# A change to a kernel

A Trainium2 kernel in raw Bass. Each change is traced through the code before it is run; then its result is given, and at the end why.

## The inputs

From the reference program:

~~~python
D_MODEL = 1024
BATCH = 1
SEQ = 512
DEPTH = 1
CHUNK = 64
Q_BLOCK = 128
PLE_DIM = 256
D_MIX = D_MODEL
D_ATTN = D_MIX // 2
D_CONV = D_MIX - D_ATTN
N_HEADS_A = 4
HEAD_DIM_V = D_ATTN // N_HEADS_A
HEAD_DIM_QK = HEAD_DIM_V // 2
CONV_WIDTH = 3
N_IN_PARTS = 8
D_IN = 4 * D_ATTN + 4 * D_CONV
EPS = 1e-6
SUBLN_EPS = 1e-5
N_META = 16
MLA_HEADS = 8
MLA_Q_RANK = 384
MLA_KV_RANK = 256
MLA_NOPE = 128
MLA_ROPE = 64
MLA_V = 128
ROPE_HALF = MLA_ROPE // 2
ROPE_THETA = 10000.0
GLA_HEADS = 4
GLA_DK = D_MODEL // 2
GLA_DV = D_MODEL
GLA_HK = GLA_DK // GLA_HEADS
GLA_HV = GLA_DV // GLA_HEADS
GLA_GATE_RANK = 16
GLA_TAU = 16.0
GLA_CHUNK = 16
PEER_HEADS = 8
PEER_NKEYS = 128
PEER_EXPERTS = PEER_NKEYS * PEER_NKEYS
PEER_QDIM = 256
PEER_HALF = PEER_QDIM // 2
PEER_TOPK = 16
PEER_BLOCK = 16
SPLITS = (MLA_Q_RANK, MLA_KV_RANK, MLA_ROPE, GLA_DK, GLA_DK, GLA_DV, GLA_GATE_RANK, GLA_DV, D_MODEL, D_MODEL)
_drawn_inputs = setup_inputs
def setup_inputs(seed=0):
    out = dict(first_inputs(seed))
    for name, value in second_inputs(seed + 1).items():
        if name != "x":
            out[name + "_2"] = value
    return out
def setup_inputs(seed=0):
    import zlib
    import numpy as np
    out = dict(_drawn_inputs(seed))
    spreads = {}
    factors = {'lambda_k1': 2.709,
     'lambda_q2': 2.903,
     'subln_gain': 3.712,
     'post_norm_gain': 2.822,
     'ple_norm_gain': 4.058,
     'norm_mix_2': 3.971,
     'mla_q_norm_2': 8.0,
     'mla_kv_norm_2': 8.0,
     'qn_nope_2': 8.0,
     'qn_pe_2': 8.0,
     'kn_nope_2': 8.0,
     'kn_pe_2': 8.0,
     'gla_b_a_2': 3.8,
     'gla_norm_2': 22.13,
     'norm_ffn_2': 25.768}
    for name, (base, spread) in spreads.items():
        noise = np.random.default_rng([zlib.crc32(name.encode()), seed]).standard_normal(out[name].shape)
        drawn = base * np.exp(spread * noise) if base else spread * noise
        out[name] = __import__('jax').numpy.asarray(drawn.astype(out[name].dtype))
    for name, factor in factors.items():
        out[name] = (out[name] * factor).astype(out[name].dtype)
    return out
~~~

## The kernel

This version passes the check below. Parts that the changes do not touch are left out, as marked.

~~~python
from contextlib import ExitStack
import numpy as np
import concourse.bass as bass
from concourse import mybir
F32 = mybir.dt.float32
BF16 = mybir.dt.bfloat16
F32R = mybir.dt.float32r
U32 = mybir.dt.uint32
ALU = mybir.AluOpType
ACT = mybir.ActivationFunctionType
AX_X = mybir.AxisListType.X
P = 128
D = 1024
KD = D // P
T = 512
TT = T // P
META = 16
TM = T + META
# ... lines 19 to 25 left out
HM = 8
ROPE = 64
# ... lines 28 to 38 left out
HALF = 64
# ... lines 40 to 42 left out
TWO = 128
KEPT = (1 + (1 - 4 / TWO) ** 0.5) / 2
TWO_SUM = 1 / TWO + (1 - KEPT) ** 2
# ... lines 46 to 52 stand in the diff
VSLOTS, CSLOTS = 6, 4
def quads_of(g):
    n = g - BEFORE
# ... lines 56 to 72 left out
VEC = {}
_at = 0
for _name, _n in (("pre", 8), ("mix", 8), ("subln", 1), ("conv", 12), ("post", 8), ("ple", 8), ("qnorm", 3),
                  ("kvnorm", 2), ("qn", 1), ("kn", 1), ("qp", 1), ("kp", 1), ("ba", 4), ("gnorm", 2),
# ... lines 77 to 79 left out
NVEC = _at
FRONT = ("q0", "k0", "v0", "q1", "k1", "v1", "c0", "u0", "c1", "u1", "zc0", "zc1", "b0", "b1", "za0", "za1")
WEIGHTS = ([(name, 8, 256, True) for name in FRONT]
# ... lines 83 to 90 stand in the diff
           + [(f"gg{m}", 8, 256, True) for m in range(4)]
           + [(f"{g}{m}", 8, 256, True) for m in range(4) for g in ("tb", "ob")]
           + [(f"w2{m}", 8, 256, True) for m in range(4)] + [(f"pq{m}", 8, 256, True) for m in range(HP)])
# ... lines 94 to 97 left out
WN = {w[0]: n for n, w in enumerate(WEIGHTS)}
WAT = {}
_at = 0
for _name, _k, _n, _ in WEIGHTS:
    WAT[_name] = _at
    _at += _k * _n
SPLIT = [w[0] for w in WEIGHTS if w[3]]
# ... lines 105 to 112 left out
VALUES_AT = {4: 0, 5: 1, 6: 2}
# ... lines 114 to 118 left out
HALF_M = TM // 2
MF = slice(T - HALF_M, T + HALF_M)
# ... lines 121 to 191 left out
def last_job(name):
# ... lines 193 to 196 left out
    last = {"gq": (1,), "gv": (TT,)}.get(name[:-1], ())
    return (name[:-1], int(name[-1]), *last)
NORMS = ([("n1", D, True), ("sl0", 128, False), ("sl1", 128, False), ("post", D, True), ("ple", D, True),
# ... lines 200 to 203 left out
NORM = {n[0]: k for k, n in enumerate(NORMS)}
# ... lines 205 to 208 left out
def build(nc, A):
    ctx = ExitStack()
    with ctx:
        def sb(name, shape, dt=F32):
            return ctx.enter_context(nc.sbuf_tensor(name, shape, dt))
        def sem(name):
            return ctx.enter_context(nc.semaphore(name))
# ... lines 216 to 219 left out
        wring, wparts = both("wring", [P, (NW + NU) * WSLOT])
# ... lines 221 to 227 left out
        AREA = 25600
        area, area_parts = both("area", [P, AREA])
# ... lines 230 to 233 left out
        def V(name, i=0):
            at, _ = VEC[name]
            return vec[:, at + i:at + i + 1]
        def view(start, *dims):
            n = int(np.prod(dims))
            assert start + n <= AREA, (start, dims)
            flat = area[:, start:start + n]
            if len(dims) == 1:
                return flat
            if len(dims) == 2:
                return flat.rearrange("p (a b) -> p a b", a=dims[0])
            return flat.rearrange("p (a b c) -> p a b c", a=dims[0], b=dims[1])
        def blocks(start, width=T):
# ... lines 247 to 277 left out
        kn = view(6144, HM, TM)
        mv = view(10368, TT, 1024)
        mvm = view(14464, 1024)
        ya = qn
        cq = view(15488, 3, T)
        ckv = view(17024, 2, TM)
        mpt = rt[:, :, :].rearrange("p a b -> p (a b)")[:, 0:TT * T].rearrange("p (i b t) -> p i b t", i=TT, b=TT)
        mptm = view(19584, T)
# ... lines 286 to 292 stand in the diff
        gvm = view(20352, 1024)
        oT = view(9280, KD, T)
        la = view(13376, TM)
# ... lines 296 to 311 left out
        at = 10240
# ... lines 313 to 368 left out
        part_rounded = sem("part_rounded")
# ... lines 370 to 384 left out
        normed = sem("normed")
# ... lines 386 to 388 left out
        stats_ready = sem("stats_ready")
        exp_done = sem("exp_done")
        probs_ready = sem("probs_ready")
# ... lines 392 to 397 stand in the diff
        cumulated = sem("cumulated")
        level_diff = sem("level_diff")
        level_exp = sem("level_exp")
# ... lines 401 to 423 left out
        u_in = [sem(f"u_in{i}") for i in range(len(USLOT))]
# ... lines 425 to 441 left out
        def pair(key):
            n = JOB[key] % NPAIR
            return ps[:, 2 * n:2 * n + 2, :]
        def flat(key):
            return pair(key).rearrange("p a b -> p (a b)")
# ... lines 447 to 450 left out
        def fills(ins, key):
            ins.then_inc(filled[JOB[key] % NPAIR], 1)
        def empties(ins, key):
            ins.then_inc(emptied[JOB[key] % NPAIR], 1)
        def slot(ring, index, name):
            _, k, n, _ = WEIGHTS[WN[name]]
# ... lines 457 to 464 stand in the diff
        def part_job(name):
            return {"qn": "uqn", "qp": "uqp", "kn": "kn"}[name[0:2]], int(name[2:])
        part_sq = [sqbuf[:, 1056:2112], sqbuf[:, 0:1056], sqbuf[:, 2112:3168], sqbuf[:, 3168:4224]]
        part_rt = [rt[:, 0, :], rt[:, 1, :], view(21376, 1056), view(22432, 1056)]
        def norm_sq(name):
            if name in PARTS:
                return part_sq[PARTS.index(name) % 4]
            k = NORM[name]
# ... lines 473 to 477 left out
        def _(sp):
# ... lines 479 to 516 left out
            def load_u(t):
                if t >= len(USLOT):
                    sp.wait_ge(pre_done, t - len(USLOT) + 1)
                sp.dma_start(u_raw[t % len(USLOT)], A["uT"][t, :, :]).then_inc(u_in[t % len(USLOT)], 16)
# ... lines 521 to 597 left out
        def _(pe):
            def claim(key):
                if JOB[key] >= NPAIR:
                    n = JOB[key] - NPAIR
                    pe.wait_ge(emptied[n % NPAIR], n // NPAIR + 1)
            def arrived(name):
                g = WN[name]
                pe.wait_ge(w_in[g % NW], 16 * (g // NW + 1))
            def pieces(width):
                return ((0, 0, HALF_M), (HALF_M, HALF_M, HALF_M)) if width == TM else ((0, 0, T),)
            def project(key, name, tiles, src, k_tiles, width=T):
                claim(key)
                arrived(name)
                out = flat(key)
                w = W(name)
                base = MF.start if width == TM else 0
                for a, m in enumerate(tiles):
                    for at, src_at, n in pieces(width):
                        c = base + a * 512 + at
                        for k in range(k_tiles):
                            mm = pe.matmul(out[:, c:c + n], w[:, k, m * P:(m + 1) * P],
                                           src[:, k, src_at:src_at + n], start=(k == 0), stop=(k == k_tiles - 1))
                fills(mm, key)
            def split_arrived(name):
                pe.wait_ge(weights_split, SPLIT.index(name) + 1)
                return W_parts(name)
            def two(out, a_parts, b_parts, first, last):
                (a_up, a_rest), (b_up, b_rest) = a_parts, b_parts
                pe.matmul(out, a_up, b_up, start=first, stop=False)
                return pe.matmul(out, a_rest, b_rest, start=False, stop=last)
            def h_parts(k, a, n):
                return h_upper[:, k, a:a + n], h_lower[:, k, a:a + n]
            def project_h(key, width=T, ready=None, tiles=None):
                name = f"{key[0]}{key[1]}"
                claim(key)
                up, low = split_arrived(name)
                out = flat(key)
                if tiles is None:
                    tiles = range(max(1, WEIGHTS[WN[name]][2] // P))
                for m in tiles:
                    for at, _, n in pieces(width):
                        for k in range(KD):
                            if ready is not None and m == 0 and at == 0:
                                pe.wait_ge(h_ready, ready + k + 1)
                            d = slice(m * P, (m + 1) * P)
                            c = (m - tiles[0]) * 512 + at + (MF.start if width == TM else 0)
                            mm = two(out[:, c:c + n], (up[:, k, d], low[:, k, d]),
                                       h_parts(k, at, n), k == 0, k == KD - 1)
                fills(mm, key)
            def project_parts(key, parts, turn, order=range(KD), first=None):
                claim(key)
                up, low = split_arrived(f"{key[0]}{key[1]}")
                for m in range(2):
                    d = slice(m * P, (m + 1) * P)
                    for n, k in enumerate(order):
                        if (key[1] == 0 if first is None else first) and m == 0 and n % 2 == 0:
                            pe.wait_ge(pair_split, 4 * turn + n // 2 + 1)
# ... lines 655 to 660 stand in the diff
                up, low = split_arrived(name)
                for a, t in enumerate(tiles):
                    n = P if t < TT else META
                    for k in range(KD):
# ... lines 665 to 684 stand in the diff
                claim(key)
                pe.wait_ge(squared, squared_count(name))
                sq = norm_sq(name)
                out = flat(key)
                base = MF.start if width == TM else 0
                for a, starts in enumerate(groups):
                    for at, src_at, w in pieces(width):
                        o = base + a * 512 + at
                        for n, c in enumerate(starts):
                            mm = pe.matmul(out[:, o:o + w], ones[rows, :], sq[rows, c + src_at:c + src_at + w],
                                           start=(n == 0), stop=(n == len(starts) - 1))
                fills(mm, key)
            def big_sums(name, width=T, pairs=range(4)):
# ... lines 698 to 700 left out
                sq = norm_sq(name)[:, 0:KD * width].rearrange("p (k t) -> p k t", k=KD)
                for m in pairs:
                    if name in ADDED:
                        pe.wait_ge(pair_added, 4 * ADDED.index(name) + m + 1)
                    else:
                        pe.wait_ge(squares, 4 * BIG.index(name) + m + 1)
# ... lines 707 to 717 left out
            def first_query(m):
# ... lines 719 to 726 left out
                up, low = W_parts("q0")
# ... lines 728 to 734 left out
            def first_key():
                key = ("k", 0)
                claim(key)
                up, low = split_arrived("k0")
# ... lines 739 to 744 left out
            def first_value():
                key = ("v", 0)
                claim(key)
                up, low = split_arrived("v0")
# ... lines 749 to 816 left out
            def mix_out(m, a, ks):
# ... lines 818 to 820 left out
                up, low = split_arrived(f"wo{m}")
# ... lines 822 to 852 left out
            def latent_query(c, pairs):
# ... lines 854 to 856 left out
                up, low = split_arrived(f"cq{c}")
# ... lines 858 to 871 left out
            project_h(("ckv", 0), TM, ready=KD)
            sums("cq", ones, [[0, T, 2 * T]])
            project_h(("ckv", 1), TM)
            project_h(("kpe", 0), TM)
            sums("ckv", ones, [[0, TM]], TM)
            def rotate_key():
                claim(("rot", "kpe"))
                pe.wait_ge(normed, NORM["kpe"] + 1)
                rotated = flat(("rot", "kpe"))[:, MF]
                for at in (0, HALF_M):
                    mm = pe.matmul(rotated[:, at:at + HALF_M], C("rot")[LATE, :], kp[LATE, at:at + HALF_M],
                                   start=True, stop=True)
                fills(mm, ("rot", "kpe"))
# ... lines 885 to 899 stand in the diff
                    sums(name, ones, [[0], [T]])
                elif kind == "qp":
                    sums(name, heads64, [[0], [T]])
                else:
                    sums(name, ones, [[0]], TM)
            def rotate_queries(m):
                key = ("rot", m)
                claim(key)
                pe.wait_ge(normed, NORM[f"qp{m}"] + 1)
                for a in range(2):
                    mm = pe.matmul(pair(key)[:, a, :], C("rot"), qp[:, 2 * m + a, :], start=True, stop=True)
                fills(mm, key)
            for g, names in enumerate(PART_GROUPS):
# ... lines 913 to 919 left out
                if g == 1:
                    rotate_key()
                if g == ROTATE_AT:
# ... lines 923 to 933 stand in the diff
                claim(key)
                if i == 0:
                    pe.wait_ge(normed, NORM[f"kn{h}"] + 1)
# ... lines 937 to 940 left out
                nk = META + (i + 1) * P
                for at, n in ((0, HALF_M), (HALF_M, HALF_M)) if nk == TM else ((0, nk),):
                    pe.matmul(out[:, at:at + n], qn[:, h, i * P:(i + 1) * P], kn[:, h, at:at + n], start=True, stop=False)
                    mm = pe.matmul(out[:, at:at + n], qp[:, h // 2, i * P:(i + 1) * P], kp_wide[h % 2][:, at:at + n],
                                   start=False, stop=True)
                fills(mm, key)
# ... lines 947 to 997 left out
            def gate_quarter(h, q):
# ... lines 999 to 1002 left out
                up, low = split_arrived(f"ta{h}") if q == 0 else W_parts(f"ta{h}")
# ... lines 1004 to 1092 left out
            def mixed_out(m, a, ks):
# ... lines 1094 to 1096 left out
                up, low = split_arrived(f"w2{m}")
# ... lines 1098 to 1116 left out
            def raw_query(h, pairs):
# ... lines 1118 to 1120 left out
                up, low = split_arrived(f"pq{h}")
# ... lines 1122 to 1151 left out
            def hidden(out, t):
                first, rest = u_two[t % len(USLOT)]
# ... lines 1154 to 1218 left out
        def _(act):
# ... lines 1220 to 1228 left out
            def round_w(i):
                name = SPLIT[i]
                g = WN[name]
# ... lines 1232 to 1241 stand in the diff
            def square(name, dst, src):
                k = NORM[name]
                back = 1 if (NORMS[k][2] or NORMS[k - 1][2]) else 2
                if k >= back:
                    when_filled(act, ("ss", NORMS[k - back][0]))
                act.activation(dst, src, ACT.Square).then_inc(squared, 1)
            def root(name, width, eps="eps"):
                k = NORM[name]
                if k >= 2:
                    act.wait_ge(normed, k - 1)
                when_filled(act, ("ss", name))
                r = rt[:, k % 2, 0:width]
                src = flat(("ss", name))[:, MF if width == TM and name != "mix" else slice(0, width)]
# ... lines 1255 to 1257 left out
            def square_two(name, m, src, width=T, scale=1.0):
# ... lines 1259 to 1261 left out
                dst = sqbuf[:, 0:KD * width].rearrange("p (k t) -> p k t", k=KD)[:, 2 * m:2 * m + 2, :]
                act.activation(dst, src, ACT.Square, scale=scale).then_inc(squares, 1)
# ... lines 1264 to 1268 left out
            for m in range(4):
# ... lines 1270 to 1273 left out
                act.activation(W_parts("q0")[0][:, k, :], W("q0")[:, k, :], ACT.Copy, scale=GAIN).then_inc(first_up, 1)
# ... lines 1275 to 1282 left out
            def round_h(turn, name, width, between={}):
                for k in range(KD):
                    if k < KD - 1:
                        act.wait_ge(norm_part, (KD - 1) * turn + k + 1)
                    else:
                        act.wait_ge(normed, NORM[name] + 1)
# ... lines 1289 to 1390 left out
            round_h(1, "mix", TM, {3: SPLIT.index("ckv0"), 6: SPLIT.index("ckv1")})
            when_filled(act, ("ss", "mix"))
            when_emptied(act, ("cq", 0))
            act.activation(sqbuf[:, 0:2 * T].rearrange("p (a b) -> p a b", a=2), cq[:, 0:2, :], ACT.Square)
            when_emptied(act, ("cq", 1))
            square("cq", sqbuf[:, 2 * T:3 * T], cq[:, 2, :])
            def copy_tm(key, dst, rows=slice(0, P)):
                when_filled(act, key)
                act.activation(dst[rows, 0:META], flat(key)[rows, MF.start + T:MF.stop], ACT.Copy, scale=SCALE)
                empties(act.activation(dst[rows, META:TM], flat(key)[rows, MF.start:MF.start + T], ACT.Copy, scale=SCALE),
                        key)
# ... lines 1402 to 1407 stand in the diff
            when_filled(act, ("kpe", 0))
            act.activation(gaT[0:16, :], flat(("kpe", 0))[0:16, MF], ACT.Copy, scale=SCALE)
# ... lines 1410 to 1417 stand in the diff
                n = PARTS.index(name)
# ... lines 1419 to 1427 stand in the diff
                    n = PARTS.index(name)
                    key = ("ss", name)
                    width = TM if name[0:2] == "kn" else 1024
                    act.wait_ge(normed, NORM[PARTS[n - 4] if n >= 4 else "kpe"] + 1)
                    when_filled(act, key)
                    src = flat(key)[:, MF] if width == TM else flat(key)
                    empties(act.activation(part_rt[n % 4][:, 0:width], src, ACT.Ln, bias=V("eps"),
                                           scale=1.0 / NORMS[NORM[name]][1]), key)
                for name in names:
                    n = PARTS.index(name)
# ... lines 1438 to 1448 stand in the diff
            def exps_m(u):
                h, i = UNITS_M[u]
                n = (i + 1) * P + META
# ... lines 1452 to 1455 left out
                empties(act.activation(mp[:, u % 3, 0:n], unit_scores(u), ACT.Exp, bias=st[:, 1:2],
# ... lines 1457 to 1459 left out
            def copy_gv(g, t):
                key = ("gv", g, t)
                cols = slice(256 * g, 256 * g + 256)
                if t < TT:
                    copy_out(key, gv[:, t, cols], flat(key)[:, 0:256], scale=SCALE)
                else:
                    copy_out(key, gvm[0:META, cols], flat(key)[0:META, 0:256], scale=SCALE)
# ... lines 1467 to 1472 stand in the diff
                key = ("MT", u)
                when_filled(act, key)
                act.activation(mptm[0:META, i * P:(i + 1) * P], flat(key)[0:META, 512:640], ACT.Copy)
                empties(act.activation(mpt[:, i, 0:i + 1, :], flat(key)[:, 0:(i + 1) * P].rearrange(
                    "p (b t) -> p b t", b=i + 1), ACT.Copy), key)
                if u + 2 < len(UNITS_M):
                    exps_m(u + 2)
                if u in SIDE_M:
                    key = SIDE_M[u]
                    g, m = key[0:2]
                    if g == "gq":
                        copy_out(key, gq[:, 2 * m + key[2], :], flat(key)[:, 0:T], scale=SCALE * HK ** -0.5)
# ... lines 1485 to 1599 left out
            def round_u(t):
                act.wait_ge(u_in[t % len(USLOT)], 16 * (t // len(USLOT) + 1))
# ... lines 1602 to 1615 left out
            def gelu(g, j):
# ... lines 1617 to 1619 left out
                act.activation(hid_out[g % 2][:, j, :], ps[:, j, :], ACT.Gelu, scale=float(SCALE)).then_inc(gelu_done, 1)
# ... lines 1621 to 1633 left out
            def round_coefs(n):
                act.wait_ge(coef_mult, n + 1)
                act.activation(c_two[n % CSLOTS][0], coef[n % CSLOTS], ACT.Copy).then_inc(coef_rounded, 1)
# ... lines 1637 to 1649 left out
            act.activation(w_hi, entT[:, 2, :], ACT.Copy).then_inc(gates_rounded, 1)
            act.activation(iota_ps, C("iota"), ACT.Copy).then_inc(places_copied, 1)
# ... lines 1652 to 1677 left out
        def _(dve):
# ... lines 1679 to 1683 left out
            def inverse(name, width):
                dve.wait_ge(rooted, NORM[name] + 1)
                return rt[:, NORM[name] % 2, 0:width]
            def scale_by(dst, src, gain, r, last=None):
                ins = dve.scalar_tensor_tensor(dst, src, gain, r, ALU.mult, ALU.mult)
                if last:
                    ins.then_inc(normed, 1)
            def big_norm(name, gain, dst, src, width=T):
# ... lines 1692 to 1694 left out
                dve.wait_ge(normed, NORM[name] + 1)
# ... lines 1696 to 1699 left out
            def gain(m, src, name, dst):
# ... lines 1701 to 1703 left out
            def split_gained(turn, m, parts, src):
                dve.wait_ge(gained_up, 4 * turn + m + 1)
                x = slice(2 * m, 2 * m + 2)
                dve.scalar_tensor_tensor(parts[1][:, x, :], parts[0][:, x, :], float(SCALE - 1), src[:, x, :], ALU.mult,
                                         ALU.subtract).then_inc(gained_low, 1)
# ... lines 1709 to 1717 left out
            def add_squares(name, m, width=T):
                sq = sqbuf[:, 0:KD * width].rearrange("p (k t) -> p k t", k=KD)
                dve.wait_ge(squares, 4 * BIG.index(name) + m + 1)
                dve.tensor_tensor(sq[:, 2 * m, :], sq[:, 2 * m, :], sq[:, 2 * m + 1, :], ALU.add).then_inc(pair_added, 1)
            def split_norm(turn, name, gain, width, between={}):
                r = inverse(name, width)
                def lower(k):
                    dve.wait_ge(h_rounded_k, KD * turn + k + 1)
                    dve.scalar_tensor_tensor(h_lower[:, k, 0:width], h_upper[:, k, 0:width], float(SCALE - 1),
                                             normed_x[:, k, 0:width], ALU.mult, ALU.subtract).then_inc(h_ready, 1)
                for k in range(KD):
                    ins = dve.scalar_tensor_tensor(normed_x[:, k, 0:width], resid[:, k, 0:width], V(gain, k), r,
                                                   ALU.mult, ALU.mult)
                    ins.then_inc(norm_part if k < KD - 1 else normed, 1)
# ... lines 1732 to 1742 left out
            def stats_a(u):
# ... lines 1744 to 1748 left out
                for m in range(2):
                    ins = dve.scalar_tensor_tensor(probs[:, u % 3, m, 0:nk], C("dist", T - nk, T), -SLOPES[h] / SCALE_A,
# ... lines 1751 to 1767 left out
            def split_pair(n, parts, k, src):
                dve.wait_ge(pair_rounded, n + 1)
                dve.scalar_tensor_tensor(parts[1][:, k:k + 2, :], parts[0][:, k:k + 2, :], float(SCALE - 1),
                                         src[:, k:k + 2, :], ALU.mult, ALU.subtract).then_inc(pair_split, 1)
            def conv_part(m):
                for a in (2 * m, 2 * m + 1):
                    dst = mixin[:, 4 + a, :]
# ... lines 1775 to 1781 left out
            def gate_heads(n):
                mx = mixin[:, 2 * n:2 * n + 2, :]
                dve.wait_ge(normed, NORM[f"sl{n}"] + 1)
# ... lines 1785 to 1848 left out
            def scale_latent(c):
                r = rt[:, NORM["mix"] % 2, 0:T]
                when_filled(dve, ("cq", c))
                if c == 0:
                    ins = dve.scalar_tensor_tensor(cq[:, 0:2, :], pair(("cq", 0)), float(SCALE),
                                                   r.unsqueeze(1).to_broadcast([P, 2, T]), ALU.mult, ALU.mult)
                else:
                    ins = dve.scalar_tensor_tensor(cq[:, 2, :], flat(("cq", 1))[:, 0:T], float(SCALE), r, ALU.mult,
                                                   ALU.mult)
                empties(ins, ("cq", c))
            split_norm(1, "mix", "mix", TM, {3: lambda: scale_latent(0), 6: lambda: scale_latent(1)})
# ... lines 1860 to 1872 stand in the diff
                when_filled(dve, key)
                empties(dve.tensor_tensor(tmp, turned, sin, ALU.mult), key)
                link(dve.tensor_tensor(dst, dst, cos, ALU.mult))
                when_emptied(dve, key)
                dve.tensor_tensor(dst, dst, tmp, ALU.add).then_inc(roped, 1)
            def part(name):
                kind, m = name[0:2], int(name[2:])
                key = part_job(name)
                r = part_rt[PARTS.index(name) % 4]
                if kind == "kn":
                    return kn[:, m, :], flat(key)[:, MF], r[:, 0:TM]
                return ((qn if kind == "qn" else qp)[:, 2 * m:2 * m + 2, :], pair(key),
                        r[:, 0:1024].rearrange("p (a b) -> p a b", a=2))
# ... lines 1886 to 1901 stand in the diff
                    dve.wait_ge(rooted, NORM[name] + 1)
                    when_emptied(dve, part_job(name))
                    scale_by(dst, dst, V(name[0:2]), r, True)
            for g, names in enumerate(PART_GROUPS):
                if g in VALUES_AT:
                    copy_values(VALUES_AT[g])
# ... lines 1908 to 1912 left out
                if g == 0:
                    rope(0, ("rot", "kpe"), kp[LATE, :], flat(("rot", "kpe"))[LATE, MF], C("cos")[LATE, :],
# ... lines 1915 to 1946 left out
            def level_difference(h, n):
# ... lines 1948 to 1950 left out
                dve.tensor_tensor(wl[n % 2].rearrange("p (b x) -> p b x", x=2 * s), b, mid,
                                  ALU.subtract).then_inc(level_diff, 1)
# ... lines 1953 to 1955 left out
            def choose(h, n):
                key = ("lev", h, n)
                when_filled(dve, key)
                src = flat(key)[:, 0:T].rearrange("p (c t) -> p c t", c=TT)
# ... lines 1960 to 1980 left out
            for h in range(HG):
                for n in range(1, 8):
# ... lines 1983 to 1993 left out
                    if n == 5:
                        dve.wait_ge(decays, h + 1)
                        dve.tensor_tensor(qb, qb, gq[:, h, :], ALU.mult).then_inc(qb_ready, 1)
# ... lines 1997 to 2001 left out
                dve.tensor_tensor(kl[0][:, T:TM], b[:, TM - 1:TM].to_broadcast([P, META]), b[:, T:TM],
                                  ALU.subtract).then_inc(kd_diff, 1)
# ... lines 2004 to 2017 left out
                for c in range(1, TT):
                    ins = dve.scalar_tensor_tensor(state[:, c, :], state[:, c - 1, :], dec[:, c - 1:c],
# ... lines 2020 to 2027 left out
            dve.wait_ge(normed, NORM[f"g{HG - 1}"] + 1)
# ... lines 2029 to 2061 left out
            for k in range(KD):
                ins = dve.scalar_tensor_tensor(hs[:, k, :], xs[:, k, :], V("ffn", k), r, ALU.mult, ALU.mult)
# ... lines 2064 to 2092 left out
            for h in range(HP):
# ... lines 2094 to 2098 left out
                for lo, hi, at, n in ((0, 4, 0, TOPK), (4, TOPK, CA, 4)):
                    ins = dve.tensor_tensor(cand[:, :, at:at + (hi - lo) * n].rearrange("p t (a b) -> p t a b", b=n),
# ... lines 2101 to 2105 left out
                ins = dve.tensor_tensor(ent[:, :, 2, heads], best, best[:, :, 0:1].to_broadcast([P, TT, TOPK]),
# ... lines 2107 to 2132 left out
            for t in range(TT):
                e3 = ent[:, t, 2, :].rearrange("p (h k) -> p h k", h=HP)
                ins = dve.tensor_tensor(e3, e3, bsum[:, t, :].unsqueeze(2).to_broadcast([P, HP, TOPK]), ALU.mult)
            ins.then_inc(entries, 1)
            def one_hots(n):
                q = n % 4
                tokens = slice(4 * n, 4 * n + 4)
# ... lines 2140 to 2147 left out
            def add_quad(n):
# ... lines 2149 to 2151 left out
                dst = stage[:, piece % 2, :].rearrange("p (j t) -> p t j", t=HALF)
                dve.wait_ge(spread, n + 1)
                dve.tensor_copy(dst[:, 4 * i:4 * i + 4, :], spread_out(n)).then_inc(copied, 1)
            def split_v(n):
                dve.wait_ge(v_rounded, n + 1)
                first, rest = [m.rearrange("p j d -> p (j d)") for m in v_two[n % VSLOTS]]
                dve.scalar_tensor_tensor(rest, first, KEPT * TWO, v_raw[n % VSLOTS], ALU.mult, ALU.subtract
                                         ).then_inc(v_split, 1)
            def multiply_coefs(n):
# ... lines 2161 to 2163 left out
                for j in range(2):
                    c = coef[n % CSLOTS][:, j * T:(j + 1) * T].rearrange("p (n t) -> p n t", t=HALF)
                    ins = dve.tensor_tensor(c, c, gslot[g % 2][:, :, 2 * (n % 2) + j, :], ALU.mult)
                ins.then_inc(coef_mult, 1)
            def split_coefs(n):
                dve.wait_ge(coef_rounded, n + 1)
                first, rest = c_two[n % CSLOTS]
# ... lines 2171 to 2174 left out
            dve.tensor_tensor(w_lo, entT[:, 2, :], w_hi, ALU.subtract).then_inc(gates_split, 1)
# ... lines 2176 to 2198 left out
                dve.scalar_tensor_tensor(x, ps[:, m, :], 1.0 / TWO_SUM, x, ALU.mult, ALU.add).then_inc(added, 1)
        @block.gpsimd
        def _(pool):
# ... lines 2202 to 2214 stand in the diff
                for m in range(4):
                    k = slice(2 * m, 2 * m + 2)
                    pool.wait_ge(first_up, m + 1)
                    pool.wait_ge(w_first[m], 16)
                    ins = nc.gpsimd.tensor_tensor(rest[:, k, :], up[:, k, :], W("q0")[:, k, :], ALU.subtract)
                    ins.then_inc(first_low if m < 3 else weights_split, 1)
            lower_first()
            for i in range(1, len(SPLIT) - 2):
# ... lines 2223 to 2230 left out
            def split_u(t):
                pool.wait_ge(u_rounded, t + 1)
                first, rest = u_two[t % len(USLOT)]
                for a in range(0, 1024, PIECE):
                    ins = nc.gpsimd.tensor_tensor(rest[:, a:a + PIECE], first[:, a:a + PIECE],
# ... lines 2236 to 2267 left out
def tables():
    c = np.zeros((P, NCONST), np.float32)
    def put(name, m):
        at, n = CONST[name]
# ... lines 2272 to 2277 left out
    for m in range(P):
        low = m % ROPE < ROPE // 2
# ... lines 2280 to 2283 left out
    at = T - P + r[:, None]
# ... lines 2285 to 2294 left out
    half = ROPE // 2
# ... lines 2296 to 2301 left out
def kernel(**inputs):
# ... lines 2303 to 2312 left out
        at, n = VEC[name]
# ... lines 2314 to 2334 left out
    def cut(name, m, width=256):
# ... lines 2336 to 2339 left out
    at = 0
    two = {}
    for g, n in (("cq", 384), ("ckv", 256), ("kpe", 64), ("gq", 512), ("gk", 512), ("gv", 1024), ("ga", 16),
                 ("gg", 1024), ("ta", 1024), ("tb", 1024)):
        two[g] = w2[:, at:at + n]
# ... lines 2345 to 2372 left out
    A, ins = {}, {}
# ... lines 2374 to 2383 left out
~~~

## The check

Each version is built for the chip and then run in the instruction-level simulator with its race detector on. The run must end, and the outputs must be finite and agree with the reference within bounds. A version can fail by a data race, a semaphore race, a deadlock, NaN or inf, wrong values, a read of memory that it has not written, or a refusal by the build. The simulator fills memory that was never written with NaN and refuses most reads of bytes that still belong to an earlier tile. The race detector takes semaphore waits and drains, with what follows from them, as order. Queue order serves between TensorE's matmuls and transposes, except in the row-tile case below; on another engine it does not order a compute instruction's write after an earlier compute instruction's read, whatever the distance. It also counts as data races, when nothing orders them, two engines on one PSUM bank and 32-partition quadrant, reads included; two matmuls from different row tiles of one tiling mode into one bank and quadrant; and two Pool instructions in which different Q7 cores both read or both write the same 16 partitions, the cores being counted from each operand's start partition. A wait on an engine's compute instruction covers its earlier compute instructions. Most reads of SBUF or PSUM bytes last written under another tensor's name are refused, padding included.

## Change 1, to the kernel above

~~~diff
--- before.py
+++ after.py
@@ -46,7 +46,7 @@
 SCALE = 128
 GAIN = (SCALE - 1) / SCALE
 TILES = EG * GROUPS
-USLOT = (1, 2, 3, 5, 0, 4)
+USLOT = (1, 2, 3, 4, 0, 5)
 STORES = 4
 LEAD = 3
 HALVES = 2 * GROUPS
@@ -83,8 +83,8 @@
            + [(f"wo{m}", 8, 256, True) for m in range(4)] + [("ple", 2, 1024, False)]
            + [(f"pg{m}", 8, 256, True) for m in range(4)]
            + [("cq0", 8, 256, True), ("cq1", 8, 128, True), ("ckv0", 8, 128, True), ("ckv1", 8, 128, True),
-              ("kpe0", 8, 128, True), ("uqn0", 3, 512, False), ("uqn1", 3, 512, False), ("uqp", 3, 512, False),
-              ("ukv0", 2, 1024, False), ("ukv1", 2, 1024, False), ("gq0", 8, 256, True), ("gq1", 8, 256, True)]
+              ("kpe0", 8, 128, True), ("uqn0", 3, 512, True), ("uqn1", 3, 512, True), ("uqp", 3, 512, True),
+              ("ukv0", 2, 1024, True), ("ukv1", 2, 1024, True), ("gq0", 8, 256, True), ("gq1", 8, 256, True)]
            + [(f"gk{h}", 8, 128, True) for h in range(HG)]
            + [(f"gv{g}", 8, 256, True) for g in range(4)]
            + [(f"{g}{m}", 8, 256, g == "ta") for m in range(4) for g in ("ta", "oa")]
@@ -286,7 +286,11 @@
         mp = sq_hi[:, 0:3 * TM].rearrange("p (a b) -> p a b", a=3)
         kp_wide = [view(24016, TM), view(24544, TM)]
         kp = kp_wide[1]
-        rot_tmp = view(19584, 1056)
+        CQ_PARTS = (area_parts[:, 18112:19648].rearrange("p (k t) -> p k t", k=3),
+                    area_parts[:, 15488:17024].rearrange("p (k t) -> p k t", k=3))
+        CKV_UP = (area_parts[:, 20736:20736 + TM], area_parts[:, 25072:25072 + TM])
+        CKV_LOW = area_parts[:, 17024:17024 + 2 * TM].rearrange("p (k t) -> p k t", k=2)
+        rot_tmp = view(19648, 1056)
         gq = sqbuf[:, 0:HG * T].rearrange("p (a b) -> p a b", a=HG)
         gk = view(21376, HG, TM)
         gv = view(15488, TT, 1024)
@@ -392,6 +396,9 @@
         x2_ready = sem("x2_ready")
         roped = sem("roped")
         kp_doubled = sem("kp_doubled")
+        latent_normed = sem("latent_normed")
+        latent_rounded = sem("latent_rounded")
+        latent_split = sem("latent_split")
         neg_max = sem("neg_max")
         mprobs = sem("mprobs")
         zbias = sem("zbias")
@@ -457,8 +464,12 @@
             return ring[:, index * WSLOT:index * WSLOT + k * n].rearrange("p (k n) -> p k n", k=k)
         def W(name):
             return slot(wring, WN[name] % NW, name)
+        def ckv_parts(k, a, n):
+            return CKV_UP[k][:, a:a + n], CKV_LOW[:, k, a:a + n]
         def W_parts(name):
             return slot(wparts, NW + SPLIT.index(name) % NU, name), slot(wparts, WN[name] % NW, name)
+        def in_row(m):
+            return m.rearrange("p k n -> p (k n)")
         def unit_scores(u):
             n = META + (UNITS_M[u][1] + 1) * P
             return flat(("MS", u))[:, MF] if n == TM else flat(("MS", u))[:, 0:n]
@@ -655,6 +666,23 @@
                         mm = two(pair(key)[:, m, :], (up[:, k, d], low[:, k, d]),
                                    (parts[0][:, k, :], parts[1][:, k, :]), n == 0, n == KD - 1)
                 fills(mm, key)
+            def project_latent(key, name, tiles, parts_at, k_tiles, width=T, ready=None):
+                claim(key)
+                up, low = split_arrived(name)
+                out = flat(key)
+                base = MF.start if width == TM else 0
+                for a, m in enumerate(tiles):
+                    d = slice(m * P, (m + 1) * P)
+                    for at, src_at, n in pieces(width):
+                        c = base + a * 512 + at
+                        for k in range(k_tiles):
+                            if ready is not None and a == 0 and at == 0:
+                                pe.wait_ge(latent_split, ready + k + 1)
+                            mm = two(out[:, c:c + n], (up[:, k, d], low[:, k, d]), parts_at(k, src_at, n), k == 0,
+                                       k == k_tiles - 1)
+                fills(mm, key)
+            def cq_parts(k, a, n):
+                return CQ_PARTS[0][:, k, a:a + n], CQ_PARTS[1][:, k, a:a + n]
             def tokens_h(key, tiles):
                 name = f"{key[0]}{key[1]}"
                 claim(key)
@@ -665,20 +693,16 @@
                         mm = two(flat(key)[0:n, a * 256:a * 256 + 256], h_parts(k, t * P, n),
                                    (up[:, k, :], low[:, k, :]), k == 0, k == KD - 1)
                 fills(mm, key)
-            def tokens(key, name, tiles, src, k_tiles, col0, width):
+            def values(t):
+                key = ("mv", t)
                 claim(key)
-                arrived(name)
-                out = flat(key)
-                w = W(name)
-                at = 0
-                for t in tiles:
-                    n = P if t < TT else META
-                    t0 = META + t * P if t < TT else 0
-                    for c in range(0, width, 512):
-                        for k in range(k_tiles):
-                            mm = pe.matmul(out[0:n, at:at + 512], src[:, k, t0:t0 + n],
-                                           w[:, k, col0 + c:col0 + c + 512], start=(k == 0), stop=(k == k_tiles - 1))
-                        at += 512
+                up, low = split_arrived("ukv1")
+                n = P if t < TT else META
+                t0 = META + t * P if t < TT else 0
+                for c in range(0, 1024, 512):
+                    for k in range(2):
+                        mm = two(flat(key)[0:n, c:c + 512], ckv_parts(k, t0, n),
+                                   (up[:, k, c:c + 512], low[:, k, c:c + 512]), k == 0, k == 1)
                 fills(mm, key)
             def sums(name, ones, groups, width=T, rows=slice(0, P)):
                 key = ("ss", name)
@@ -885,15 +909,12 @@
             def project_part(name):
                 kind, m = name[0:2], int(name[2:])
                 if kind == "qn":
-                    if m == 0:
-                        pe.wait_ge(normed, NORM["cq"] + 1)
-                    project(("uqn", m), f"uqn{m // 2}", (2 * (m % 2), 2 * (m % 2) + 1), cq, 3)
+                    project_latent(("uqn", m), f"uqn{m // 2}", (2 * (m % 2), 2 * (m % 2) + 1), cq_parts, 3,
+                                   ready=0 if m == 0 else None)
                 elif kind == "qp":
-                    project(("uqp", m), "uqp", (2 * m, 2 * m + 1), cq, 3)
+                    project_latent(("uqp", m), "uqp", (2 * m, 2 * m + 1), cq_parts, 3)
                 else:
-                    if m == 0:
-                        pe.wait_ge(normed, NORM["ckv"] + 1)
-                    project(("kn", m), "ukv0", (m,), ckv, 2, TM)
+                    project_latent(("kn", m), "ukv0", (m,), ckv_parts, 2, TM, ready=3 if m == 0 else None)
             def sum_part(name):
                 kind = name[0:2]
                 if kind == "qn":
@@ -923,11 +944,11 @@
                     rotate_queries(0)
                     rotate_queries(1)
                 if g in VALUES_AT:
-                    tokens(("mv", VALUES_AT[g]), "ukv1", (VALUES_AT[g],), ckv, 2, 0, 1024)
+                    values(VALUES_AT[g])
             for name in PART_GROUPS[-1]:
                 sum_part(name)
             for t in LAST_VALUES:
-                tokens(("mv", t), "ukv1", (t,), ckv, 2, 0, 1024)
+                values(t)
             def scores_m(u):
                 h, i = UNITS_M[u]
                 key = ("MS", u)
@@ -1232,10 +1253,10 @@
                 act.wait_ge(w_in[g % NW], 16 * (g // NW + 1))
                 if i >= NU:
                     when_filled(act, last_job(SPLIT[i - NU]))
-                up, raw = W_parts(name)[0], W(name)
-                half = WEIGHTS[g][1] // 2
-                for k in (slice(0, half), slice(half, 2 * half)):
-                    act.activation(up[:, k, :], raw[:, k, :], ACT.Copy, scale=GAIN).then_inc(part_rounded, 1)
+                up, raw = in_row(W_parts(name)[0]), in_row(W(name))
+                half = WEIGHTS[g][1] * WEIGHTS[g][2] // 2
+                for n in (slice(0, half), slice(half, 2 * half)):
+                    act.activation(up[:, n], raw[:, n], ACT.Copy, scale=GAIN).then_inc(part_rounded, 1)
             def copy_out(key, dst, src, func=ACT.Copy, scale=1.0):
                 when_filled(act, key)
                 empties(act.activation(dst, src, func, scale=scale), key)
@@ -1402,6 +1423,13 @@
             round_w(SPLIT.index("kpe0"))
             copy_tm(("ckv", 0), ckv[:, 0, :])
             root("cq", T)
+            for k in range(3):
+                if k < 2:
+                    act.wait_ge(latent_normed, k + 1)
+                else:
+                    act.wait_ge(normed, NORM["cq"] + 1)
+                act.activation(CQ_PARTS[0][:, k, :], cq[:, k, :], ACT.Copy, scale=1.0 / SCALE).then_inc(latent_rounded, 1)
+            round_w(SPLIT.index("uqn0"))
             copy_tm(("ckv", 1), ckv[:, 1, :])
             when_emptied(act, ("ckv", 1))
             square("ckv", norm_sq("ckv")[:, 0:2 * TM].rearrange("p (k t) -> p k t", k=2), ckv)
@@ -1410,8 +1438,15 @@
             copy_tm(("kpe", 0), kp, LATE)
             when_emptied(act, ("kpe", 0))
             square("kpe", norm_sq("kpe")[LATE, 0:TM], kp[LATE, :])
+            round_w(SPLIT.index("uqn1"))
             root("ckv", TM)
             root("kpe", TM)
+            for k in range(2):
+                if k:
+                    act.wait_ge(normed, NORM["ckv"] + 1)
+                else:
+                    act.wait_ge(latent_normed, 3)
+                act.activation(CKV_UP[k], ckv[:, k, :], ACT.Copy, scale=1.0 / SCALE).then_inc(latent_rounded, 1)
             def square_part(name):
                 key = part_job(name)
                 sq = norm_sq(name)
@@ -1419,9 +1454,10 @@
                 when_filled(act, ("ss", PARTS[n - 4] if n >= 4 else ("ckv", "kpe", "mix", "mix")[n]))
                 when_filled(act, key)
                 if name[0:2] == "kn":
-                    ins = act.activation(sq[:, 0:TM], flat(key)[:, MF], ACT.Square)
+                    ins = act.activation(sq[:, 0:TM], flat(key)[:, MF], ACT.Square, scale=SCALE)
                 else:
-                    ins = act.activation(sq[:, 0:1024].rearrange("p (a b) -> p a b", a=2), pair(key), ACT.Square)
+                    ins = act.activation(sq[:, 0:1024].rearrange("p (a b) -> p a b", a=2), pair(key), ACT.Square,
+                                         scale=SCALE)
                 ins.then_inc(squared, 1)
             def roots(names):
                 for name in names:
@@ -1438,11 +1474,12 @@
                     r = part_rt[n % 4][:, 0:TM if name[0:2] == "kn" else 1024]
                     when_emptied(act, ("ss", name))
                     act.activation(r, r, ACT.Exp, scale=-0.5).then_inc(rooted, 1)
+            PREPARED = (("uqp",), ("ukv0",), ("ukv1",), (), (), (), ("gq0",))
             for g, names in enumerate(PART_GROUPS):
                 for name in names:
                     square_part(name)
-                if g in (1, 2):
-                    round_w(SPLIT.index(f"gq{g - 1}"))
+                for name in PREPARED[g]:
+                    round_w(SPLIT.index(name))
                 if g:
                     roots(PART_GROUPS[g - 1])
             roots(PART_GROUPS[-1])
@@ -1467,6 +1504,7 @@
                     round_w(SPLIT.index(f"gv{g}") + NU)
             exps_m(0)
             exps_m(1)
+            round_w(SPLIT.index("gq1"))
             for u, (h, i) in enumerate(UNITS_M):
                 if h and i == 0:
                     copy_m(h - 1)
@@ -1860,13 +1898,24 @@
             when_emptied(dve, ("cq", 1))
             dve.memset(kp_wide[0][LATE, :], 0.0)
             dve.memset(kp_wide[1][EARLY, :], 0.0)
+            def split_latent(n, low, up, src):
+                dve.wait_ge(latent_rounded, n + 1)
+                dve.scalar_tensor_tensor(low, up, float(SCALE - 1), src, ALU.mult, ALU.subtract).then_inc(latent_split, 1)
+            def scale_latent_part(dst, gain, r, last):
+                ins = dve.scalar_tensor_tensor(dst, dst, gain, r, ALU.mult, ALU.mult)
+                ins.then_inc(normed if last else latent_normed, 1)
             r = inverse("cq", T)
             for k in range(3):
-                scale_by(cq[:, k, :], cq[:, k, :], V("qnorm", k), r, k == 2)
+                scale_latent_part(cq[:, k, :], V("qnorm", k), r, k == 2)
+                if k:
+                    split_latent(k - 1, CQ_PARTS[1][:, k - 1, :], CQ_PARTS[0][:, k - 1, :], cq[:, k - 1, :])
+            split_latent(2, CQ_PARTS[1][:, 2, :], CQ_PARTS[0][:, 2, :], cq[:, 2, :])
             r = inverse("ckv", TM)
             for k in range(2):
-                scale_by(ckv[:, k, :], ckv[:, k, :], V("kvnorm", k), r, k == 1)
+                scale_latent_part(ckv[:, k, :], V("kvnorm", k), r, k == 1)
             scale_by(kp[LATE, :], kp[LATE, :], V("kp")[LATE, :], inverse("kpe", TM)[LATE, :], True)
+            for k in range(2):
+                split_latent(3 + k, CKV_LOW[:, k, :], CKV_UP[k], ckv[:, k, :])
             def rope(n, key, dst, turned, cos, sin, tmp):
                 if n:
                     dve.wait_ge(roped, n)
@@ -1886,16 +1935,16 @@
             def copy_part(name):
                 dst, src, _ = part(name)
                 dve.wait_ge(squared, squared_count(name))
-                empties(dve.tensor_copy(dst, src), part_job(name))
+                empties(dve.tensor_scalar(dst, src, float(SCALE), None, ALU.mult), part_job(name))
             for name in PART_GROUPS[0]:
                 copy_part(name)
             def copy_values(t):
                 key = ("mv", t)
                 when_filled(dve, key)
                 if t < TT:
-                    empties(dve.tensor_copy(mv[:, t, :], flat(key)), key)
+                    empties(dve.tensor_scalar(mv[:, t, :], flat(key), float(SCALE), None, ALU.mult), key)
                 else:
-                    empties(dve.tensor_copy(mvm[0:META, :], flat(key)[0:META, :]), key)
+                    empties(dve.tensor_scalar(mvm[0:META, :], flat(key)[0:META, :], float(SCALE), None, ALU.mult), key)
             def scale_parts(names):
                 for name in names:
                     dst, _, r = part(name)
@@ -2202,13 +2251,13 @@
             pool.wait_ge(first_consts, 32)
             def split_group(i):
                 name = SPLIT[i]
-                k = WEIGHTS[WN[name]][1]
-                up, rest = W_parts(name)
+                _, k, n, _ = WEIGHTS[WN[name]]
+                up, rest = [in_row(m) for m in W_parts(name)]
                 for m in range(4):
-                    d = slice(k * m // 4, k * (m + 1) // 4)
+                    d = slice(k * n * m // 4, k * n * (m + 1) // 4)
                     if m % 2 == 0:
                         pool.wait_ge(part_rounded, 2 * i - 1 + m // 2)
-                    ins = nc.gpsimd.tensor_tensor(rest[:, d, :], up[:, d, :], W(name)[:, d, :], ALU.subtract)
+                    ins = nc.gpsimd.tensor_tensor(rest[:, d], up[:, d], in_row(W(name))[:, d], ALU.subtract)
                 ins.then_inc(weights_split, 1)
             def lower_first():
                 up, rest = W_parts("q0")
~~~

### Trace

1. The hunks, in order.
- `USLOT` swaps 4 and 5, the ring slots of the `u` loads.
- `WEIGHTS`: uqn0, uqn1, uqp, ukv0, ukv1 become split weights, so SPLIT gains five names.
- New views `CQ_PARTS`, `CKV_UP`, `CKV_LOW`; `rot_tmp` moves from 19584 to 19648.
- Three new semaphores: `latent_normed`, `latent_rounded`, `latent_split`.
- New helpers `ckv_parts` and `in_row`.
- PE: `project_latent`, `cq_parts`, and `values` in place of `tokens`; the `normed` waits become `latent_split` waits.
- ACT: flattened `round_w`, five new latent roundings, more `round_w` calls, squares scaled by SCALE, `PREPARED`, and gq1 moved.
- DVE: scaling interleaved with splits; copies multiplied by SCALE.
- Pool: flattened `split_group`.

2. SPLIT indices. FRONT takes 0-15, wo 16-19, pg 20-23, cq0 24, cq1 25, ckv0 26, ckv1 27, kpe0 28. New are uqn0 29, uqn1 30, uqp 31, ukv0 32, ukv1 33; gq0 goes from 29 to 34 and gq1 from 30 to 35. Does ACT still round in that order? It rounds kpe0, uqn0, uqn1, then PREPARED gives uqp, ukv0, ukv1, gq0, and gq1 follows `exps_m(1)`. That is 28 to 35 with none missing. Later calls are relative, such as `SPLIT.index(f"gv{g}") + NU`.

3. Counts for weight 29. Pool waits `part_rounded >= 2*29-1 = 57` for m=0 and 58 for m=2. q0 does not increment `part_rounded`, so ACT's two increments for index 29 are its 57th and 58th. For uqn0, 3*512 = 1536 elements: ACT halves of 768, Pool quarters of 384. For ukv0, 2048 gives 1024 and 512. Each pair of quarters lies in the half awaited. The flattening matters for k=3, where the old `half` would be 1. Pool operands are all SBUF on the same partitions.

4. Slot reuse. `round_w` waits on `last_job(SPLIT[i - NU])`. NU is not printed; the new ordering and the 4/5 swap in USLOT fit NW=4, NU=2, where an odd shift of five exchanges the two upper slots. Would `last_job("uqp")` reach `int("p")`? Lines 193 to 196 stand before that return and are left out, so nothing is guessed from them. With NU=2, uqn0 follows ckv1, uqn1 follows kpe0, uqp follows uqn0's last job, ukv0 follows uqn1's, ukv1 follows uqp's, gq0 follows ukv0's, gq1 follows ukv1's.

5. Can those waits close a cycle? `PREPARED` has seven entries; four qn, two qp and eight kn parts make fourteen, two per group if evenly grouped. Then uqp is rounded after qn0 and qn1 are filled and squared; ukv0 after qn2 and qn3; ukv1 after the qp parts; gq0 after kn7. PE first needs uqp in group 2, ukv0 in group 3 and ukv1 for values at group 4, each later than its rounding. gq1 needs the last mv job, which PE issues before the scores that `exps_m(0)` already awaits. No cycle appears in the printed lines.

6. Earlier ACT order: `root("cq")`, cq roundings, uqn0, `copy_tm(("ckv", 1))`. uqn0 needs ckv1 filled, which the copy needs anyway. uqn1 needs kpe0 filled, already awaited by the kpe copy. PE's ckv sums wait for a square that ACT issues after these, but ACT waits for nothing beyond the kpe0 projection there.

7. Latent handshake. DVE scales cq[0], giving `latent_normed` 1; cq[1] gives 2, then `split_latent(0)` waits `latent_rounded` 1; cq[2] gives `normed`, then split 1 waits 2; split 2 waits 3. ACT's waits are 1, 2 and `NORM["cq"] + 1`. For ckv, DVE raises `latent_normed` to 3, then `normed`, then scales kp after kpe's root. ACT issues both roots before the CKV roundings, so DVE is not blocked. Splits 3 and 4 wait 4 and 5.
PE's qn0 waits 1, 2, 3 (ready=0, k=0..2); kn0 waits 4, 5. Each semaphore has one incrementing engine, and `normed` still gets one increment per norm.

8. In-place lows: `CQ_PARTS[1]` is 15488:17024, exactly cq, and `CKV_LOW` is 17024:18080, exactly ckv. Could DVE overwrite what ACT is reading? `split_latent` waits for ACT's rounding of that k, which itself waited for DVE's scaling; that also orders DVE's same-engine read, needed since the Trainium skill says the Vector drain does not make read-after-write safe. The low has the same address pattern as its source, so no partial overlap arises.

9. New space. CQ upper is 18112:19648, ending where `rot_tmp` (19648:20704) starts. `CKV_UP[0]` is 20736:21264, below part_rt at 21376. `CKV_UP[1]` is 25072:25600, from the end of kp_wide[0..1] (24544+528) to AREA exactly. mptm (19584) overlaps 64 columns of CQ upper, and gvm (20352) overlaps `CKV_UP[0]`; gv covers cq and ckv. ACT writes all of these after waiting for later PE jobs, whose fills come after PE's latent reads. gaT's address is in omitted lines, as are older views of these ranges; no printed live view conflicts.

10. Arithmetic. Let w_up = 127w/128 + e, w_low = w_up - w = -w/128 + e; x_up = x/128 + f, x_low = 127x_up - x = -x/128 + 127f. The sum of products is wx(127+1)/16384 = wx/128; the single terms in e and f cancel. So PSUM holds one 128th. Squares use scale=SCALE, copies of qn, qp, kn multiply by SCALE, and both branches of `copy_values` do. Every consumer of these PSUM jobs is scaled once.

11. Shapes. kn: 264-column pieces at MF.start, inside one bank each. Values: t=3 reads tokens 400:528; t=4 reads 0:16 and writes 16 rows; 512 output columns fill one bank as the Trainium skill allows. In kn, a=0 and at=0 carries the wait before the second piece. DVE's `tensor_scalar` reads one PSUM input, writes SBUF: legal. Pool never touches PSUM.

12. `USLOT`: the swap keeps six distinct slots. Under the odd shift, the upper slot released earlier is exchanged, matching 4 now being taken at t=3. `load_u`'s callers and their waits are left out.

13. The riskiest access is the in-place low over cq and ckv; `dve.wait_ge(latent_rounded, n + 1)` closes it. Remaining doubt lies in omitted `last_job`, area views and SP waits. No fault follows from the printed lines, so the forecast is a pass.

Verdict before the run: it passes the check (chance of passing: 80 in 100).

### Result

The version passed the check. It also gave the right result on a Trainium2 chip.

## Why change 1 passed

A near version failed with a data race:

~~~text
RaceCondition: Single-core race (core 0)
WRITE(wring) without proper synchronization with prior op READ(wring_parts) which is Pool instruction #292, but this WRITE is only synchronized with Pool instructions through #291. The current op is SDMA packets on HWDGE queue of SP (qSPDynamicHW) engines 0,1,2,3,4,5,6,7,8,9,10,11,12,13,14,15 (#101 on engine 0).
Prior Instruction I-17942 :  PL TensorTensor wait:S[part_rounded]>=141 out=[dt.float32r@wring_parts_set:[[12288, 128], [1, 512]]] in=[dt.float32r@wring_parts_set+10240:[[12288, 128], [1, 512]], dt.float32@wring_set:[[12288, 128], [1, 512]]] op=AluOpType.subtract 
[cut]
~~~

From that version to this one:

~~~diff
--- before.py
+++ after.py
@@ -47,5 +47,5 @@
 GAIN = (SCALE - 1) / SCALE
 TILES = EG * GROUPS
-USLOT = (1, 2, 3, 5, 0, 4)
+USLOT = (1, 2, 3, 4, 0, 5)
 STORES = 4
 LEAD = 3
~~~

The easiest break is where the `u` loads take over the weight ring. The upper half of a split weight lies in slot `NW + SPLIT.index(name) % NU`. The message's row of 12288 floats is six slots of 2048, which with the six values in `USLOT` fits NW=4 and NU=2. Five new split names move the last one, `pq7`, from index 66 to 71, so its upper half moves from slot 4 to slot 5, and `pq6`'s moves to slot 4. `USLOT = (1, 2, 3, 4, 0, 5)` keeps `pq7`'s slot for the last of the first six loads.

The near version kept `(1, 2, 3, 5, 0, 4)`. Its message fits: `part_rounded>=141` is `2 * i - 1` at i=71, and the input at +10240 is slot 5. An SP DMA wrote there, ordered only through Pool #291, likely the last subtract of `pq6`, while #292 reads `pq7`'s upper half. The write is likely the load at t=3; the message prints no destination, and SP's waits are left out. The only lines that differ are the `USLOT` order. The rule, that a DMA's write needs a wait or a drain, or what follows from them, covering a compute instruction's earlier read, comes from the message and the check.

The trace in hindsight. The forecast was right. Steps 4 and 12 decided it in outline: the odd shift of five exchanges slots 4 and 5. Neither followed it to `pq6` and `pq7` at indices 70 and 71, and step 13 ranked the in-place lows as riskiest instead.

Step 6's "a square that ACT issues after these" holds for uqn0's rounding but is false if "these" takes in uqn1: the ckv square precedes `round_w(SPLIT.index("uqn1"))`.

Steps 4, 5, 9 and 12 rested on left-out lines: NU and `last_job`, the part groups, older area views, and SP's waits. The pass settles those doubts for this build and simulator run, and the chip run gave the right result. Step 10's cancellation recounts correctly, to wx/128.

To carry over. When names are added to a list whose index modulo a ring size chooses a slot, recompute the slots of the last entries and compare them with the fixed order in which later loads reuse the ring; an odd number of additions swaps a two-slot ring.
